# A change to a kernel

A Trainium2 kernel in raw Bass. Each change is traced through the code before it is run; then its result is given, and at the end why.

## The inputs

From the reference program:

~~~python
D_MODEL = 1024
BATCH = 1
SEQ = 2048
DEPTH = 1
CHUNK = 64
Q_BLOCK = 128
A_HEADS = 4
A_DH = D_MODEL // 16
B_HEADS = 8
B_DH = D_MODEL // 16
IDX_HEADS = 16
IDX_DH = 64
TOPK_MAX = 256
D_FF = 4 * D_MODEL
EPS = 1e-6
D_MIX = A_HEADS * 2 * A_DH + B_HEADS * B_DH
IN_SIZES = (A_HEADS * 2 * A_DH, A_HEADS * 2 * A_DH, A_HEADS * 2 * A_DH,
            B_HEADS * B_DH, B_DH, B_DH,
            IDX_HEADS * IDX_DH, IDX_DH, IDX_HEADS)
N_IN = sum(IN_SIZES)
kernel_name = "hybrid_diffattn_dsa_adaln_block"
_drawn_inputs = setup_inputs
def setup_inputs(seed: int = 0) -> dict:
    key = jax.random.key(seed)
    ks = jax.random.split(key, 16)
    nrm = jax.random.normal
    f32 = jnp.float32
    return {
        "x": nrm(ks[0], (BATCH, SEQ, D_MODEL), f32),
        "c": nrm(ks[1], (BATCH, D_MODEL), f32),
        "norm1_g": 1.0 + 0.02 * nrm(ks[2], (DEPTH, D_MODEL), f32),
        "norm2_g": 1.0 + 0.02 * nrm(ks[3], (DEPTH, D_MODEL), f32),
        "w_ada": nrm(ks[4], (DEPTH, D_MODEL, 6 * D_MODEL), f32) * D_MODEL ** -0.5,
        "b_ada": 0.02 * nrm(ks[5], (DEPTH, 6 * D_MODEL), f32),
        "w_in": nrm(ks[6], (DEPTH, D_MODEL, N_IN), f32) * D_MODEL ** -0.5,
        "lam_q1": 0.1 * nrm(ks[7], (DEPTH, A_DH), f32),
        "lam_k1": 0.1 * nrm(ks[8], (DEPTH, A_DH), f32),
        "lam_q2": 0.1 * nrm(ks[9], (DEPTH, A_DH), f32),
        "lam_k2": 0.1 * nrm(ks[10], (DEPTH, A_DH), f32),
        "subln_g": 1.0 + 0.02 * nrm(ks[11], (DEPTH, 2 * A_DH), f32),
        "w_out": nrm(ks[12], (DEPTH, D_MIX, D_MODEL), f32) * D_MIX ** -0.5,
        "w_ff1": nrm(ks[13], (DEPTH, D_MODEL, D_FF), f32) * D_MODEL ** -0.5,
        "w_ff2": nrm(ks[14], (DEPTH, D_FF, D_MODEL), f32) * D_FF ** -0.5,
        "final_g": 1.0 + 0.02 * nrm(ks[15], (D_MODEL,), f32),
    }
def setup_inputs(seed=0):
    import zlib
    import numpy as np
    out = dict(_drawn_inputs(seed))
    spreads = {}
    factors = {'norm2_g': 10.555,
     'lam_q1': 37.576,
     'lam_k1': 59.432,
     'lam_q2': 33.307,
     'lam_k2': 53.107,
     'subln_g': 7.725,
     'final_g': 7.947}
    for name, (base, spread) in spreads.items():
        noise = np.random.default_rng([zlib.crc32(name.encode()), seed]).standard_normal(out[name].shape)
        drawn = base * np.exp(spread * noise) if base else spread * noise
        out[name] = __import__('jax').numpy.asarray(drawn.astype(out[name].dtype))
    for name, factor in factors.items():
        out[name] = (out[name] * factor).astype(out[name].dtype)
    return out
~~~

## The kernel

This version passes the check below. Parts that the changes do not touch are left out, as marked.

~~~python
import math
from contextlib import ExitStack
import concourse.bass as bass
from concourse import mybir
F32 = mybir.dt.float32
F32R = mybir.dt.float32r
I32 = mybir.dt.int32
U8 = mybir.dt.uint8
ALU = mybir.AluOpType
ACT = mybir.ActivationFunctionType
AX = mybir.AxisListType
P = 128
SEQ = 2048
DM = 1024
KT = DM // P
FF = 4 * DM
NB = SEQ // P
GT = 512
NG = SEQ // GT
# ... lines 20 to 24 left out
R_AQ, R_AK, R_AV, R_BQ, R_BK, R_BV, R_IQ, R_IK, R_IW = 0, 512, 1024, 1536, 2048, 2112, 2176, 3200, 3264
TOPK = min(256, SEQ // 4)
# ... lines 27 to 33 left out
SHIFT_EXP = -12.0 * math.log(2.0)
def bc(ap, n=P):
    return ap.partition_broadcast(n)
class Scratch:
    def __init__(self, nc):
        def t(name, shape):
            return nc.dram_tensor("dram_" + name, shape, F32, kind="Internal").ap()
        self.proj_hi = t("proj_hi", [CT * P, SEQ])
        self.proj_lo = t("proj_lo", [CT * P, SEQ])
# ... lines 43 to 50 stand in the diff
            return ctx.enter_context(nc.sbuf_tensor(name, shape, dt))
        self.ident = sb("ident", [P, P])
        self.cols = sb("cols", [P, 4, KT])
        self.neg_lam = sb("neg_lam", [P, 1])
def modulation(nc, keep, scr, c, norm1_g, norm2_g, w_ada, b_ada, lam_q1, lam_k1, lam_q2, lam_k2):
    EC = 6 * DM // GT
    w_view = w_ada[0].rearrange("(p k) e -> p k e", k=KT)
    with ExitStack() as ctx:
        def sb(name, shape, dt=F32):
            return ctx.enter_context(nc.sbuf_tensor(name, shape, dt))
        def sem(name):
            return ctx.enter_context(nc.semaphore(name))
        WB = 3
        w = sb("ada_w", [P, WB, KT, GT])
        bias = sb("ada_bias", [P, 6 * DM])
        mod = sb("ada_mod", [P, 6, DM])
        gn = sb("ada_gn", [P, 2, DM])
        rows = sb("ada_rows", [P, 2, DM])
# ... lines 69 to 92 left out
        with nc.Block() as block:
            @block.sync
            def _(sp):
# ... lines 96 to 107 left out
                sp.dma_start(scr.gates[0:1, :], mod[0:1, 2, :]).then_inc(s_gate, 16)
                sp.dma_start(scr.gates[1:2, :], mod[0:1, 5, :]).then_inc(s_gate, 16)
# ... lines 110 to 117 left out
            def _(act):
                act.wait_ge(s_in, 16 * 5)
                nc.scalar.activation(ecol[:], ccol[:], ACT.Exp, scale=-1.0).then_inc(s_exp, 1)
# ... lines 121 to 123 left out
            def _(dve):
# ... lines 125 to 137 left out
                for n in range(2):
                    nc.vector.tensor_tensor_reduce(out=lamj[:], in0=lamt[:, 2 * n, :], in1=lamt[:, 2 * n + 1, :],
                                                   scale=1.0, scalar=0.0, op0=ALU.mult, op1=ALU.add,
# ... lines 141 to 151 left out
                for n, m in enumerate((1, 4)):
                    nc.vector.scalar_tensor_tensor(out=rows[:, n, :], in0=mod[:, m, :], scalar=1.0, in1=gn[:, n, :],
# ... lines 154 to 157 left out
            def _(pe):
# ... lines 159 to 168 left out
                for a, row in enumerate((rows[0:1, 0, :], mod[0:1, 0, :], rows[0:1, 1, :], mod[0:1, 3, :])):
                    for k in range(KT):
                        mm = nc.tensor.matmul(cps[:, a * KT + k:a * KT + k + 1], row[:, k * P:(k + 1) * P],
                                              ones[0:1, 0:1], start=True, stop=True)
                mm.then_inc(s_cps, 1)
def projection(nc, keep, scr, x, w_in):
# ... lines 175 to 177 left out
    EV = 4
    with ExitStack() as ctx:
        def sb(name, shape, dt=F32):
            return ctx.enter_context(nc.sbuf_tensor(name, shape, dt))
        def sem(name):
            return ctx.enter_context(nc.semaphore(name))
        ht_hi = sb("ht_hi", [P, KT, SEQ], F32R)
        ht_lo = sb("ht_lo", [P, KT, SEQ], F32R)
        xt = sb("xt", [P, TG, DM])
        junk = sb("junk", [P, DM])
        ss = sb("ss", [P, NB])
        rstd = sb("rstd", [P, NB])
        u = sb("u", [P, 2, GT])
        w_raw = sb("w_raw", [P, 2, KT, P])
        w_hi = sb("w_hi", [P, 2, KT, P], F32R)
        w_lo = sb("w_lo", [P, 2, KT, P], F32R)
# ... lines 194 to 199 stand in the diff
        s_ss = sem("s_sum_squares")
        s_var = sem("s_variance")
        s_std = sem("s_std")
        s_rstd = sem("s_rstd")
        s_xn = sem("s_x_normed")
        s_tp = sem("s_x_transposed")
        s_u = sem("s_h")
        s_hh = sem("s_h_hi")
        s_hl = sem("s_h_lo")
        s_w = [sem(f"s_w_in{n}") for n in range(2)]
        s_whi = sem("s_w_hi")
        s_wlo = sem("s_w_lo")
        s_mm = sem("s_products")
        s_ehi = sem("s_evac_hi")
# ... lines 214 to 219 stand in the diff
        with nc.Block() as block:
            @block.gpsimd
            def _(pool):
                for t in range(2):
                    pool.dma_start(w_raw[:, t], w_view[:, :, t * P:(t + 1) * P]).then_inc(s_w[t], 16)
                with pool.Fori(1, CT // 2 - 1) as pair:
                    for t in range(2):
                        pool.wait_ge(s_whi, 2 * pair + t - 1)
                        pool.wait_ge(s_wlo, 2 * pair + t - 1)
                        pool.dma_start(w_raw[:, t], w_view[:, :, bass.ds(pair * (2 * P) + t * P, P)]).then_inc(s_w[t], 16)
                for t in range(2):
                    cols = P if t == 0 else LAST_COLS
                    tile = CT - 2 + t
                    pool.wait_ge(s_whi, tile - 1)
                    pool.wait_ge(s_wlo, tile - 1)
# ... lines 235 to 242 stand in the diff
            def _(sp):
                for g in range(NG):
                    if g:
                        sp.wait_ge(s_tp, KT * g)
                    sp.dma_start(xt[:], x_view[g]).then_inc(s_x, 16)
                    for n in (2 * g, 2 * g + 1):
# ... lines 249 to 257 stand in the diff
            def _(act):
                def split_w(t, n):
                    act.wait_ge(s_w[t], 16 * n)
                    return nc.scalar.activation(w_hi[:, t], w_raw[:, t], ACT.Copy)
                def evac(n, tile, done, reuse):
# ... lines 263 to 271 stand in the diff
                        if g or t:
                            act.wait_ge(s_ss, g * TG + t)
                        nc.scalar.activation(junk[:], xt[:, t, :], ACT.Square,
                                             accum_out=ss[:, g * TG + t:g * TG + t + 1]).then_inc(s_ss, 1)
                    act.wait_ge(s_var, g + 1)
                    cols = slice(g * TG, (g + 1) * TG)
                    nc.scalar.activation(rstd[:, cols], rstd[:, cols], ACT.Sqrt).then_inc(s_std, 1)
# ... lines 279 to 293 stand in the diff
                            split_w(0, pair + 2).then_inc(s_whi, 1)
                split_w(0, 2).then_inc(s_whi, 1)
                with act.Fori(1, CT // 2 - 1) as pair:
                    units(pair, False)
# ... lines 298 to 311 stand in the diff
                dve.wait_ge(s_v, 1)
                for h in range(A_HEADS):
                    nc.vector.memset(scale[:, R_AQ // P + h:R_AQ // P + h + 1], DH ** -0.5 / SLOPE_A[h])
                for h in range(B_HEADS):
                    t, r = R_BQ // P + h // 2, DH * (h % 2)
                    nc.vector.memset(scale[r:r + DH, t:t + 1], DH ** -0.5 / SLOPE_B[h])
                nc.vector.memset(scale[DH:P, CT - 1:CT], IW_SCALE).then_inc(s_sc, 1)
                dve.wait_ge(s_sc, 1)
                for g in range(NG):
                    cols = slice(g * TG, (g + 1) * TG)
                    dve.wait_ge(s_ss, (g + 1) * TG)
                    nc.vector.tensor_scalar(rstd[:, cols], ss[:, cols], 1.0 / DM, EPS, ALU.mult, ALU.add).then_inc(s_var, 1)
# ... lines 324 to 326 left out
                    for t in range(TG):
                        nc.vector.tensor_scalar(xt[:, t, :], xt[:, t, :], rstd[:, g * TG + t:g * TG + t + 1], None,
                                                ALU.mult).then_inc(s_xn, 1)
                    if g == 0:
                        for t in range(2):
                            split_w(t, t + 1)
                    for k in range(KT + 1):
                        n = g * KT + k
                        if k < KT:
                            dve.wait_ge(s_tp, n + 1)
                            if n >= 2:
                                dve.wait_ge(s_hh, n - 1)
                                dve.wait_ge(s_hl, n - 1)
                            nc.vector.tensor_scalar(u[:, k % 2, :], tps[:, k % 4, :], keep.cols[:, 0, k:k + 1],
                                                    keep.cols[:, 1, k:k + 1], ALU.mult, ALU.add).then_inc(s_u, 1)
                        if k:
                            dve.wait_ge(s_hh, n)
                            nc.vector.tensor_tensor(ht_lo[:, k - 1, g * GT:(g + 1) * GT], u[:, (k - 1) % 2, :],
# ... lines 345 to 359 stand in the diff
            @block.tensor
            def _(pe):
                def unit(n, t, g):
                    i = 0
                    for k in range(KT):
                        for a, b in ((w_hi, ht_hi), (w_hi, ht_lo), (w_lo, ht_hi)):
                            mm = nc.tensor.matmul(ps[:, n % 4, :], a[:, t, k, :], b[:, k, g * GT:(g + 1) * GT],
                                                  start=(i == 0), stop=(i == 3 * KT - 1))
                            i += 1
                    mm.then_inc(s_mm, 1)
                for g in range(NG):
                    pe.wait_ge(s_xn, TG * (g + 1))
# ... lines 372 to 379 left out
                    pe.wait_ge(s_hl, KT * (g + 1))
                    pe.wait_ge(s_wlo, 2)
                    for n in (2 * g, 2 * g + 1):
                        if n >= 4:
                            pe.wait_ge(s_elo, n - 3)
                        unit(n, first[n][1], g)
                with pe.Fori(1, CT // 2) as pair:
                    for n in range(U):
                        t, g = n // NG, n % NG
                        if g == 0:
                            pe.wait_ge(s_wlo, pair * 2 + t + 1)
                        pe.wait_ge(s_elo, pair * U + n - 3)
                        unit(n, t, g)
def values(nc, keep, scr, va, vb, iw):
    TG = GT // P
    with ExitStack() as ctx:
        def sb(name, shape, dt=F32):
            return ctx.enter_context(nc.sbuf_tensor(name, shape, dt))
        def sem(name):
            return ctx.enter_context(nc.semaphore(name))
# ... lines 400 to 409 left out
        with nc.Block() as block:
            @block.sync
            def _(sp):
                for g in range(NG):
                    if g >= 2:
                        sp.wait_ge(s_mm, (g - 1) * TG)
                    for part, src in enumerate((scr.proj_hi, scr.proj_lo)):
                        tok = slice(g * GT, (g + 1) * GT)
                        sp.dma_start(av[:, g % 2, part].bitcast(F32),
                                     src[R_AV:R_AV + 512, tok].rearrange("(c p) t -> p c t", p=P)).then_inc(s_in[g % 2], 16)
                        sp.dma_start(bw[:, g % 2, part, 0].bitcast(F32), src[R_BV:R_BV + DH, tok]).then_inc(s_in[g % 2], 16)
                        sp.dma_start(bw[0:I_HEADS, g % 2, part, 1].bitcast(F32),
                                     src[R_IW:R_IW + I_HEADS, tok]).then_inc(s_in[g % 2], 16)
            @block.scalar
            def _(act):
                nc.scalar.activation(ident_r[:], keep.ident[:], ACT.Copy).then_inc(s_id, 1)
                for n in range(NB):
# ... lines 427 to 429 left out
            def _(dve):
                for n in range(NB):
# ... lines 432 to 435 left out
            def _(pe):
                pe.wait_ge(s_id, 1)
                for n in range(NB):
# ... lines 439 to 444 left out
                    tok = slice(t * P, (t + 1) * P)
                    first = True
                    for c in range(4):
                        for part in range(2):
                            nc.tensor.matmul(ps[:, n % 4, c * P:(c + 1) * P], av[:, g % 2, part, c, tok], ident_r[:],
                                             start=first, stop=part == 1, skip_group_check=True)
                            first = False
                    first = True
                    for what, rows in ((0, DH), (1, I_HEADS)):
                        for part in range(2):
                            mm = nc.tensor.matmul(ps2[:, n % 4, what * DH:what * DH + rows],
                                                  bw[0:rows, g % 2, part, what, tok], ident_r[0:rows, 0:rows],
                                                  start=first, stop=part == 1, skip_group_check=True)
                            first = False
                    mm.then_inc(s_mm, 1)
def output(nc, keep, scr, x, subln_g, w_out):
    with ExitStack() as ctx:
        def sb(name, shape, dt=F32):
            return ctx.enter_context(nc.sbuf_tensor(name, shape, dt))
        def sem(name):
            return ctx.enter_context(nc.semaphore(name))
        wo_raw = sb("wo_raw", [P, 2, DM])
        wo_hi = sb("wo_hi", [P, KT, DM], F32R)
        wo_lo = sb("wo_lo", [P, KT, DM], F32R)
        g1 = sb("g1", [P, DM])
        gcol = sb("gcol", [P, 2])
        mix = sb("mix", [P, 2, DM])
        sq = sb("sq", [P, 4, P])
        st = sb("st", [P, 10, 4])
        xin = sb("xin", [P, 2, DM])
        x1 = sb("x1", [P, 2, DM])
        xn = sb("xn", [P, DM])
        junk = sb("junk2", [P, DM])
        ss = sb("ss2", [P, 4])
        ut = sb("ut", [P, 2, DM])
        mt_hi = sb("mt_hi", [P, KT, P], F32R)
        mt_lo = sb("mt_lo", [P, KT, P], F32R)
        h_hi = sb("h_hi", [P, 2, KT, P], F32R)
        h_lo = sb("h_lo", [P, 2, KT, P], F32R)
        mps = ctx.enter_context(nc.psum_tensor("mps", [P, DM], F32))
        hps = ctx.enter_context(nc.psum_tensor("hps", [P, DM], F32))
        ops = ctx.enter_context(nc.psum_tensor("ops", [P, 2, DM], F32))
# ... lines 487 to 504 left out
        s_xn = sem("s_x1_normed")
# ... lines 506 to 508 left out
        s_hl = sem("s_h2_lo")
        s_so = [sem(f"s_out_stored{n}") for n in range(2)]
        with nc.Block() as block:
            @block.sync
            def _(sp):
                sp.dma_start(g1[:], bc(scr.gates[0])).then_inc(s_c, 16)
                sp.dma_start(gcol[:, 0:1], subln_g[0].rearrange("(p o) -> p o", o=1)).then_inc(s_c, 16)
                for k in range(KT):
                    if k >= 2:
                        sp.wait_ge(s_wl, k - 1)
                    sp.dma_start(wo_raw[:, k % 2, :], w_out[0, k * P:(k + 1) * P, :]).then_inc(s_w[k % 2], 16)
# ... lines 520 to 541 stand in the diff
            def _(act):
                for k in range(KT):
                    act.wait_ge(s_w[k % 2], 16 * (k // 2 + 1))
                    nc.scalar.activation(wo_hi[:, k, :], wo_raw[:, k % 2, :], ACT.Copy).then_inc(s_wh, 1)
                def tile(i, slot, first):
                    act.wait_ge(s_q, i + 1)
                    nc.scalar.activation(st[:, 6:8, :], st[:, 4:6, :], ACT.Sqrt).then_inc(s_r, 1)
                    act.wait_ge(s_mu, i + 1)
                    if not first:
# ... lines 551 to 558 left out
                    nc.scalar.activation(h_hi[:, slot], ut[:, 1, :].rearrange("p (k t) -> p k t", k=KT), ACT.Copy).then_inc(s_hh, 1)
                def store_free(eng, i, slot):
                    if isinstance(i, int):
                        if i >= 2:
                            eng.wait_ge(s_so[slot], 48 * (i // 2))
                    else:
                        eng.wait_ge(s_so[slot], (i - slot) * 24)
                tile(0, 0, True)
                tile(1, 1, False)
                with act.Fori(1, NB // 2) as pair:
# ... lines 569 to 571 left out
            def _(dve):
# ... lines 573 to 580 left out
                def tile(i, slot, first):
# ... lines 582 to 609 left out
                    if not first:
                        dve.wait_ge(s_ml, i)
                    then(nc.vector.tensor_scalar(ut[:, 0, 0:512], mps[:, 0:512], gcol[:, 1:2], None, ALU.mult))
                    nc.vector.tensor_copy(ut[:, 0, 512:DM], mps[:, 512:DM]).then_inc(s_mu, 1)
# ... lines 614 to 617 left out
                    if isinstance(i, int):
                        if i >= 2:
                            dve.wait_ge(s_so[slot], 48 * (i // 2))
                    else:
                        dve.wait_ge(s_so[slot], (i - slot) * 24)
# ... lines 623 to 625 left out
                    nc.vector.tensor_scalar(ss[:, 1:2], ss[:, 0:1], 1.0 / DM, EPS, ALU.mult, ALU.add).then_inc(s_var, 1)
                    dve.wait_ge(s_std, i + 1)
                    then(nc.vector.reciprocal(ss[:, 3:4], ss[:, 2:3]))
                    if not first:
                        dve.wait_ge(s_ht, i)
                    nc.vector.tensor_scalar(xn[:], x1[:, slot], ss[:, 3:4], None, ALU.mult).then_inc(s_xn, 1)
                    dve.wait_ge(s_ht, i + 1)
                    if not first:
                        dve.wait_ge(s_hl, i)
# ... lines 635 to 640 left out
                    nc.vector.tensor_tensor(h_lo[:, slot], ut[:, 1, :].rearrange("p (k t) -> p k t", k=KT),
                                            h_hi[:, slot].bitcast(F32), ALU.subtract).then_inc(s_hl, 1)
# ... lines 643 to 645 left out
                with dve.Fori(1, NB // 2) as pair:
# ... lines 647 to 649 left out
            def _(pe):
                pe.wait_ge(s_wl, KT)
                def tile(i, slot, first):
                    pe.wait_ge(s_m, i + 1)
                    if not first:
# ... lines 655 to 661 left out
                    for half in range(2):
                        n = 0
                        for k in range(KT):
                            for a, b in ((mt_hi, wo_hi), (mt_hi, wo_lo), (mt_lo, wo_hi)):
                                mm = nc.tensor.matmul(ops[:, slot, half * 512:(half + 1) * 512], a[:, k, :],
                                                      b[:, k, half * 512:(half + 1) * 512],
# ... lines 668 to 670 left out
                    pe.wait_ge(s_xn, i + 1)
                    if not first:
# ... lines 673 to 678 left out
                with pe.Fori(1, NB // 2) as pair:
                    for slot in range(2):
                        tile(pair * 2 + slot, slot, False)
def mlp(nc, keep, scr, w_ff1, w_ff2, final_g, out):
    HALF = SEQ // 2
    HT = HALF // P
    FC = 2 * P
    NF = FC // P
    CH = FF // FC
    UN = NF * (HALF // GT)
    w1_view = w_ff1[0].rearrange("(k p) f -> p k f", p=P)
    with ExitStack() as ctx:
        def sb(name, shape, dt=F32):
            return ctx.enter_context(nc.sbuf_tensor(name, shape, dt))
        def sem(name):
            return ctx.enter_context(nc.semaphore(name))
        h_hi = sb("m_h_hi", [P, KT, HALF], F32R)
        h_lo = sb("m_h_lo", [P, KT, HALF], F32R)
        total = sb("total", [P, HT, DM])
# ... lines 698 to 700 left out
        w2_raw = sb("w2_raw", [P, NF, DM])
        w2_hi = sb("w2_hi", [P, NF, DM], F32R)
        w2_lo = sb("w2_lo", [P, NF, DM], F32R)
        relu = sb("relu", [P, 2, GT])
        sqr = sb("sqr", [P, 2, GT])
        a_hi = sb("a_hi", [P, 2, NF, HALF], F32R)
        a_lo = sb("a_lo", [P, 2, NF, HALF], F32R)
# ... lines 708 to 713 left out
        p2 = ctx.enter_context(nc.psum_tensor("p2", [P, 2, DM], F32))
        s_h = sem("s_h_in")
# ... lines 716 to 730 left out
        s_x = sem("s_x1_in")
        s_v = sem("s_dve_chain3")
        s_ss = sem("s_out_squares")
        s_var = sem("s_out_variance")
        s_std = sem("s_out_std")
        s_fin = sem("s_out_tile")
        s_o = sem("s_out_stored3")
        s_x1_used = sem("s_x1_used")
# ... lines 739 to 751 stand in the diff
                for half in range(2):
# ... lines 753 to 769 stand in the diff
                    sp.dma_start(fg, bc(final_g)).then_inc(s_g, 16)
                    for t in range(HT):
                        n = half * HT + t
                        row = n * P
                        if t:
                            sp.wait_ge(s_x1_used, n)
                        sp.dma_start(x1, scr.x1[row:row + P, :]).then_inc(s_x, 16)
                        if t:
                            sp.wait_ge(s_fin, n)
                            sp.dma_start(out[0, row - P:row, :], total[:, t - 1, :]).then_inc(s_o, 16)
                    sp.wait_ge(s_fin, (half + 1) * HT)
                    sp.dma_start(out[0, row:row + P, :], total[:, HT - 1, :]).then_inc(s_o, 16)
                sp.wait_ge(s_o, 16 * NB)
            @block.scalar
            def _(act):
# ... lines 785 to 789 left out
                def split2(n):
                    act.wait_ge(s_w2, 16 * (n + 1))
                    if not (isinstance(n, int) and n == 0):
                        act.wait_ge(s_m2, n * HT)
                    nc.scalar.activation(w2_hi[:], w2_raw[:], ACT.Copy).then_inc(s_w2h, 1)
                def hidden(n, slot):
                    if not (isinstance(n, int) and n < 2):
                        act.wait_ge(s_m2, (n - 1) * HT)
# ... lines 798 to 808 left out
                for half in range(2):
                    n0 = half * CH
# ... lines 811 to 814 left out
                    with act.Fori(0, (CH - 2) // 2) as pair:
# ... lines 816 to 819 left out
                    hidden(n0 + CH - 1, 1)
                    split2(n0 + CH - 1)
                    for t in range(HT):
                        m = half * HT + t
# ... lines 824 to 828 left out
            def _(dve):
# ... lines 830 to 840 left out
                def hidden(n, slot):
                    for u in range(UN + 1):
# ... lines 843 to 849 left out
                        if u:
                            v = u - 1
                            dve.wait_ge(s_ah, n * UN + v + 1)
                            tok = slice((v % 2) * GT, (v % 2 + 1) * GT)
                            nc.vector.tensor_tensor(a_lo[:, slot, v // 2, tok], sqr[:, v % 2, :],
                                                    a_hi[:, slot, v // 2, tok].bitcast(F32), ALU.subtract).then_inc(s_al, 1)
                def add(n):
                    for t in range(HT):
                        dve.wait_ge(s_m2, n * HT + t + 1)
                        if isinstance(n, int) and n % CH == 0:
                            dve.wait_ge(s_z, n // CH + 1)
                        else:
                            dve.wait_ge(s_t, (n - 1) * HT + t + 1)
                        nc.vector.tensor_tensor(total[:, t, :], p2[:, t % 2, :], total[:, t, :], ALU.add).then_inc(s_t, 1)
                for half in range(2):
                    n0 = half * CH
                    if half:
                        dve.wait_ge(s_o, 16 * HT)
# ... lines 868 to 880 left out
                    with dve.Fori(1, (CH - 2) // 2) as pair:
# ... lines 882 to 886 left out
                    hidden(n0 + CH - 1, 1)
                    add(n0 + CH - 2)
                    split2(n0 + CH - 1)
                    add(n0 + CH - 1)
                    dve.wait_ge(s_g, 32 * (half + 1))
                    for t in range(HT):
                        m = half * HT + t
                        dve.wait_ge(s_t, half * CH * HT + (CH - 1) * HT + t + 1)
# ... lines 895 to 898 left out
                        nc.vector.tensor_scalar(ss[:, 1:2], ss[:, 0:1], 1.0 / DM, EPS, ALU.mult, ALU.add).then_inc(s_var, 1)
# ... lines 900 to 904 left out
            def _(pe):
                def first(n):
                    pe.wait_ge(s_w1l, n + 1)
                    for u in range(UN):
# ... lines 909 to 912 left out
                        for k in range(KT):
                            for a, b in ((w1_hi, h_hi), (w1_hi, h_lo), (w1_lo, h_hi)):
# ... lines 915 to 918 left out
                def second(n, slot):
                    pe.wait_ge(s_w2l, n + 1)
                    pe.wait_ge(s_al, n * UN + UN)
                    for t in range(HT):
                        if not (isinstance(n, int) and n == 0 and t < 2):
                            pe.wait_ge(s_t, n * HT + t - 1)
                        for d in range(DM // GT):
                            i = 0
                            for f in range(NF):
                                for a, b in ((a_hi, w2_hi), (a_hi, w2_lo), (a_lo, w2_hi)):
                                    mm = nc.tensor.matmul(p2[:, t % 2, d * GT:(d + 1) * GT],
                                                          a[:, slot, f, t * P:(t + 1) * P], b[:, f, d * GT:(d + 1) * GT],
                                                          start=i == 0, stop=i == 3 * NF - 1)
                                    i += 1
# ... lines 933 to 939 stand in the diff
                    with pe.Fori(0, (CH - 2) // 2) as pair:
                        for i in range(2):
                            first(pair * 2 + (n0 + i + 2))
                            second(pair * 2 + (n0 + i + 1), (i + 1) % 2)
                    second(n0 + CH - 1, 1)
SCH = 1024
ROUNDS_PER_GROUP = TOPK_ROUNDS // 6
class Job:
# ... lines 948 to 958 left out
def attention_plan():
# ... lines 960 to 981 left out
    for i in range(NB):
        nxt = i + 1
        if 2 <= nxt < NB:
# ... lines 985 to 993 left out
        for g in range(6):
# ... lines 995 to 999 left out
            if not 2 <= nxt < NB:
                rounds = []
            front, exps = [], []
            for hh in range(2):
                n = take("head")
                group.heads.append(n)
                for part in range(1 if sparse else 2):
                    m = (2 * (g % 2) + hh) if sparse else 2 * hh + part
                    head = 2 * (g - 2) + hh if sparse else 2 * g + hh
                    hm = take("hm")
                    front += scores(i, "sparse" if sparse else ("map1", "map2")[part], head, m, unit=unit,
# ... lines 1011 to 1013 left out
                    if hh == 1 and part == 0 and not sparse:
# ... lines 1015 to 1017 left out
                    exps.append(Job("exp", group=group, hm=hm, head=head, n_head=n, length=P * (i + 1),
                                    what="sparse" if sparse else ("map1", "map2")[part]))
            half = len(rounds) // 2
            front += rounds[:half] + exps + rounds[half:]
# ... lines 1022 to 1025 left out
            if g == 5 and 2 <= nxt < NB:
# ... lines 1027 to 1029 left out
            for k in range(0, group.tiles, 2):
                turns.append(Job("turn", group=group, first=k, tiles=min(2, group.tiles - k)))
            pvs = [Job("pv", group=group, first=t.first, tiles=t.tiles, of=t, last=t is turns[-1]) for t in turns]
# ... lines 1033 to 1067 left out
def attention(nc, keep, scr, va, vb, iw):
# ... lines 1069 to 1072 left out
    for job in plan:
        if job.kind == "score" and job.unit > seen:
            seen = job.unit
            row = {"index": R_IQ, "sparse": R_BQ, "map1": R_AQ}[job.what]
            head = job.head * (2 if job.what == "map1" else 1)
            units.append([row + head * DH, job.block, 0])
        if job.kind == "score":
            units[job.unit][2] = job.n + 1
    with ExitStack() as ctx:
        def sb(name, shape, dt=F32):
            return ctx.enter_context(nc.sbuf_tensor(name, shape, dt))
        def sem(name):
            return ctx.enter_context(nc.semaphore(name))
        ka = sb("ka", [P, 2 * A_HEADS, SEQ], F32R)
        kb = sb("kb", [P, SEQ], F32R)
        ki = sb("ki", [P, SEQ], F32R)
        q_hi = sb("q_hi", [P, QU, 4, P], F32R)
        q_lo = sb("q_lo", [P, QU, 4, P], F32R)
        table = sb("table", [P, SEQ])
        rank = sb("rank", [P, 2, SEQ])
        probs = sb("probs", [P, 4, SEQ])
        second = sb("second", [P, SEQ])
# ... lines 1095 to 1097 left out
        below = sb("below", [P, SEQ], U8)
        tie = sb("tie", [P, SEQ], U8)
# ... lines 1100 to 1125 left out
        with nc.Block() as block:
            @block.sync
            def _(sp):
                def load_unit(n):
                    row, b, _ = units[n]
                    if n >= QU:
                        sp.wait_ge(s_qk, units[n - QU][2])
                    for dst, src in ((q_hi, scr.proj_hi), (q_lo, scr.proj_lo)):
                        view = src[row:row + 4 * DH, b * P:(b + 1) * P].rearrange("(m p) q -> p m q", p=DH)
                        for r in range(2):
                            sp.dma_start(dst[r * DH:(r + 1) * DH, n % QU].bitcast(F32), view).then_inc(s_q[n % QU], 16)
                load_unit(0)
                for hm in range(2 * A_HEADS):
                    for r, src in enumerate((scr.proj_hi, scr.proj_lo)):
                        sp.dma_start(ka[r * DH:(r + 1) * DH, hm].bitcast(F32),
                                     src[R_AK + hm * DH:R_AK + (hm + 1) * DH, :]).then_inc(s_k, 16)
                for dst, row in ((kb, R_BK), (ki, R_IK)):
                    for r, src in enumerate((scr.proj_hi, scr.proj_lo)):
                        sp.dma_start(dst[r * DH:(r + 1) * DH].bitcast(F32), src[row:row + DH, :]).then_inc(s_k, 16)
# ... lines 1145 to 1147 left out
            def _(pool):
                nc.gpsimd.iota(second[:].bitcast(I32), pattern=[[1, SEQ]], base=P - SEQ - (P - 1),
# ... lines 1150 to 1153 left out
                for g in groups:
# ... lines 1155 to 1160 left out
                    pool.dma_start(scr.mix[g.block * P:(g.block + 1) * P, col:col + width],
# ... lines 1162 to 1165 left out
            def _(pe):
                pe.wait_ge(s_k, 16 * 20)
                unit = -1
                for job in plan:
                    if job.kind == "score":
# ... lines 1171 to 1176 left out
                        if keys is None:
# ... lines 1178 to 1185 left out
                    elif job.kind == "turn":
                        g = job.group
                        if job.first == 0:
# ... lines 1189 to 1194 left out
                        for kk in range(job.tiles):
                            for hh in range(2):
                                tr = nc.tensor.transpose(tps[:, job.turn % 2, (2 * kk + hh) * P:(2 * kk + hh + 1) * P],
                                                         probs[:, g.heads[hh] % 4,
                                                               (job.first + kk) * P:(job.first + kk + 1) * P],
                                                         keep.ident[:])
                        tr.then_inc(s_t, 1)
                    elif job.kind == "pv":
                        g = job.group
                        pe.wait_ge(s_te, job.of.turn + 1)
                        if job.first == 0 and g.n >= 2:
                            pe.wait_ge(s_oe, g.n - 1)
                        slot = job.of.pv % 2
                        for kk in range(job.tiles):
                            kt = job.first + kk
# ... lines 1210 to 1231 left out
            def _(act):
                for job in plan:
# ... lines 1234 to 1237 left out
                    elif job.kind == "exp":
                        act.wait_ge(s_negm, job.hm + 1)
                        row = second[:, 0:job.length] if job.what == "map2" else probs[:, job.n_head % 4, 0:job.length]
                        slope = (SLOPE_B if job.what == "sparse" else SLOPE_A)[job.head]
                        nc.scalar.activation(row, row, ACT.Exp, bias=stat[:, job.hm % 8, 2:3], scale=slope,
# ... lines 1243 to 1250 left out
                    elif job.kind == "out":
# ... lines 1252 to 1255 left out
                        else:
# ... lines 1257 to 1259 left out
                            for hh in range(2):
                                o = nc.scalar.activation(mixst[:, g.n % 2, hh * P:(hh + 1) * P],
                                                         ops[:, g.n % 2, hh * P:(hh + 1) * P], ACT.Copy,
                                                         scale=rinv[:, g.heads[hh] % 8:g.heads[hh] % 8 + 1])
                            o.then_inc(s_oe, 1)
                    elif job.kind == "back":
# ... lines 1266 to 1270 left out
                        for hh in range(2):
                            o = nc.scalar.activation(mixst[:, g.n % 2, hh * DH:(hh + 1) * DH],
                                                     tps[:, job.turn % 2, hh * DH:(hh + 1) * DH], ACT.Copy,
                                                     scale=rinv[:, g.heads[hh] % 8:g.heads[hh] % 8 + 1])
                        o.then_inc(s_te, 1)
            @block.vector
            def _(dve):
# ... lines 1278 to 1289 left out
                then(nc.vector.tensor_tensor(table[:, SEQ - P:SEQ], table[:, SEQ - P:SEQ], probs[:, 1, 0:P], ALU.min))
                then(nc.vector.memset(table[0:DH, SEQ - DH:SEQ], -BIG))
# ... lines 1292 to 1295 left out
                for job in plan:
                    if job.kind in ("start", "round", "mask"):
                        length = P * (job.block + 1)
                    if job.kind == "score" and job.what == "index":
                        dve.wait_ge(s_relu, job.relu + 1)
                        got = sps[:, job.n % 2, 0:job.width]
                        dst = rank[:, job.block % 2, job.c * SCH:job.c * SCH + job.width]
                        w = iw[:, job.block, job.head:job.head + 1]
                        if job.head == 0:
                            nc.vector.tensor_scalar(dst, got, w, None, ALU.mult).then_inc(s_sf, 1)
                        else:
                            dve.wait_ge(s_sf, job.n - job.chunks + 1)
                            nc.vector.scalar_tensor_tensor(out=dst, in0=got, scalar=w, in1=dst,
                                                           op0=ALU.mult, op1=ALU.add).then_inc(s_sf, 1)
                        index_last = job.n
                    elif job.kind == "score":
                        dve.wait_ge(s_qk, job.n + 1)
                        row = second if job.what == "map2" else probs[:, job.n_head % 4, :]
# ... lines 1314 to 1321 left out
                        else:
                            a = SEQ - P * (job.block + 1) + job.c * SCH
# ... lines 1324 to 1326 left out
                        nc.vector.tensor_tensor_reduce(out=row[:, job.c * SCH:job.c * SCH + job.width],
                                                       in0=sps[:, job.n % 2, 0:job.width], in1=add, scale=1.0,
# ... lines 1329 to 1353 left out
                    elif job.kind == "start":
                        dve.wait_ge(s_sf, index_last + 1)
                        row = rank[:, job.block % 2, 0:length]
                        then(nc.vector.tensor_reduce(col(TK_G), row, AX.X, ALU.max))
                        then(nc.vector.tensor_reduce(col(TK_N), row, AX.X, ALU.min))
# ... lines 1359 to 1364 left out
                        nc.vector.memset(row[0:DH, length - DH:length], -BIG)
                        then(nc.vector.tensor_scalar(steps[:], powers[:], col(TK_R), None, ALU.mult))
                    elif job.kind == "round":
                        row = rank[:, job.block % 2, 0:length]
                        then(nc.vector.tensor_scalar(below[:, 0:length], row, col(TK_T), None, ALU.is_ge, ALU.add,
# ... lines 1370 to 1373 left out
                    elif job.kind == "mask":
                        row = rank[:, job.block % 2, 0:length]
# ... lines 1376 to 1381 left out
                        then(nc.vector.tensor_scalar(under, row, col(TK_HI), None, ALU.is_lt, ALU.add,
                                                     accum_out=col(TK_N)))
                        nc.vector.tensor_scalar(col(TK_NEED), col(TK_N), float(TOPK - length), None, ALU.add)
                        then(nc.vector.scalar_tensor_tensor(out=tied, in0=row, scalar=col(TK_LO), in1=under,
                                                            op0=ALU.is_ge, op1=ALU.mult))
                        then(nc.vector.tensor_tensor_scan(out=row, data0=tied, data1=tied, initial=0.0,
                                                          op0=ALU.add, op1=ALU.max))
                        then(nc.vector.scalar_tensor_tensor(out=tied, in0=row, scalar=col(TK_NEED), in1=tied,
                                                            op0=ALU.is_le, op1=ALU.mult))
                        then(nc.vector.tensor_tensor(under, under, tied, ALU.subtract))
                        then(nc.vector.scalar_tensor_tensor(out=row, in0=under, scalar=-BIG,
                                                            in1=table[:, SEQ - length:SEQ], op0=ALU.mult, op1=ALU.min))
def hybrid_block(nc, x, c, norm1_g, norm2_g, w_ada, b_ada, w_in, lam_q1, lam_k1, lam_q2, lam_k2,
                 subln_g, w_out, w_ff1, w_ff2, final_g, out):
    scr = Scratch(nc)
    with ExitStack() as ctx:
        keep = Keep(nc, ctx)
        modulation(nc, keep, scr, c, norm1_g, norm2_g, w_ada, b_ada, lam_q1, lam_k1, lam_q2, lam_k2)
        projection(nc, keep, scr, x, w_in)
        with ExitStack() as inner:
            va = inner.enter_context(nc.sbuf_tensor("va", [P, NB, 512], F32))
            vb = inner.enter_context(nc.sbuf_tensor("vb", [P, NB, DH], F32))
            iw = inner.enter_context(nc.sbuf_tensor("iw", [P, NB, I_HEADS], F32))
            values(nc, keep, scr, va, vb, iw)
            attention(nc, keep, scr, va, vb, iw)
        output(nc, keep, scr, x, subln_g, w_out)
        mlp(nc, keep, scr, w_ff1, w_ff2, final_g, out)
_INS = ["x", "c", "norm1_g", "norm2_g", "w_ada", "b_ada", "w_in", "lam_q1", "lam_k1", "lam_q2", "lam_k2",
        "subln_g", "w_out", "w_ff1", "w_ff2", "final_g"]
def kernel(**inputs):
# ... lines 1412 to 1420 left out
    args.append(nc.dram_tensor("out_0", (1, SEQ, DM), F32, kind="ExternalOutput").ap())
# ... lines 1422 to 1424 left out
~~~

## The check

Each version is built for the chip and then run in the instruction-level simulator with its race detector on. The run must end, and the outputs must be finite and agree with the reference within bounds. A version can fail by a data race, a semaphore race, a deadlock, NaN or inf, wrong values, a read of memory that it has not written, or a refusal by the build. The simulator fills memory that was never written with NaN and refuses most reads of bytes that still belong to an earlier tile. The race detector takes semaphore waits and drains, with what follows from them, as order. Queue order serves between TensorE's matmuls and transposes, except in the row-tile case below; on another engine it does not order a compute instruction's write after an earlier compute instruction's read, whatever the distance. It also counts as data races, when nothing orders them, two engines on one PSUM bank and 32-partition quadrant, reads included; two matmuls from different row tiles of one tiling mode into one bank and quadrant; and two Pool instructions in which different Q7 cores both read or both write the same 16 partitions, the cores being counted from each operand's start partition. A wait on an engine's compute instruction covers its earlier compute instructions. Most reads of SBUF or PSUM bytes last written under another tensor's name are refused, padding included.

## Change 1, to the kernel above

~~~diff
--- before.py
+++ after.py
@@ -43,8 +43,8 @@
         self.gates = t("gates", [2, DM])
         self.mix = t("mix", [SEQ, DM])
         self.x1 = t("x1", [SEQ, DM])
-        self.h2_hi = t("h2_hi", [P, KT, SEQ])
-        self.h2_lo = t("h2_lo", [P, KT, SEQ])
+        self.h2_hi = t("h2_hi", [SEQ, DM])
+        self.h2_lo = t("h2_lo", [SEQ, DM])
 class Keep:
     def __init__(self, nc, ctx):
         def sb(name, shape, dt=F32):
@@ -194,6 +194,7 @@
         ev_hi = sb("ev_hi", [P, EV, GT], F32R)
         ev_lo = sb("ev_lo", [P, EV, GT], F32R)
         scale = sb("scale", [P, CT])
+        cur = sb("cur_scale", [P, 2])
         tps = ctx.enter_context(nc.psum_tensor("tps", [P, 4, GT], F32))
         ps = ctx.enter_context(nc.psum_tensor("ps", [P, 4, GT], F32))
         s_x = sem("s_x_in")
@@ -214,6 +215,7 @@
         s_elo = sem("s_evac_lo")
         s_st = [sem(f"s_stored{n}") for n in range(EV)]
         s_sc = sem("s_scales")
+        s_cur = sem("s_cur_scale")
         s_v = sem("s_dve_step1")
         first = [(g, t) for g in range(NG) for t in range(2)]
         U = 2 * NG
@@ -235,8 +237,8 @@
                     pool.dma_start(w_raw[:, t, :, 0:cols],
                                    w_view[:, :, tile * P:tile * P + cols]).then_inc(s_w[t], 16)
             def store(sp, n, row, col, done):
-                for part, dst, s in ((ev_hi, scr.proj_hi, s_ehi), (ev_lo, scr.proj_lo, s_elo)):
-                    sp.wait_ge(s, done)
+                sp.wait_ge(s_elo, done)
+                for part, dst in ((ev_hi, scr.proj_hi), (ev_lo, scr.proj_lo)):
                     rows = bass.ds(row, P)
                     sp.dma_start(dst[rows, col:col + GT], part[:, n % EV, :].bitcast(F32)).then_inc(s_st[n % EV], 16)
             @block.sync
@@ -249,9 +251,9 @@
                         store(sp, n, first[n][1] * P, first[n][0] * GT, n + 1)
                 with sp.Fori(1, CT // 2) as pair:
                     rows = [sp.snap(pair * (2 * P) + t * P) for t in range(2)]
+                    done = [sp.snap(pair * U + n + 1) for n in range(U)]
                     for n in range(U):
-                        t, g = n // NG, n % NG
-                        store(sp, n, rows[t], g * GT, pair * U + n + 1)
+                        store(sp, n, rows[n // NG], n % NG * GT, done[n])
                 for n in range(EV):
                     sp.wait_ge(s_st[n], 32 * (CT * NG // EV))
             @block.scalar
@@ -263,9 +265,8 @@
                     act.wait_ge(s_mm, done)
                     if reuse is not None:
                         act.wait_ge(s_st[n % EV], reuse)
-                    act.wait_ge(s_sc, 1)
                     nc.scalar.activation(ev_hi[:, n % EV, :], ps[:, n % 4, :], ACT.Copy,
-                                         scale=scale[:, bass.ds(tile, 1)]).then_inc(s_ehi, 1)
+                                         scale=cur[:, tile:tile + 1]).then_inc(s_ehi, 1)
                 for g in range(NG):
                     act.wait_ge(s_x, 16 * (g + 1))
                     for t in range(TG):
@@ -279,15 +280,17 @@
                     if g == 0:
                         for t in range(2):
                             split_w(t, 1).then_inc(s_whi, 1)
-                        act.wait_ge(s_sc, 1)
+                        act.wait_ge(s_cur, 2)
                     for k in range(KT):
                         act.wait_ge(s_u, g * KT + k + 1)
                         nc.scalar.activation(ht_hi[:, k, g * GT:(g + 1) * GT], u[:, k % 2, :], ACT.Copy).then_inc(s_hh, 1)
                     for n in (2 * g, 2 * g + 1):
-                        evac(n, first[n][1], n + 1, 32 * (n // EV) if n >= EV else None)
+                        evac(n, n % 2, n + 1, 32 * (n // EV) if n >= EV else None)
                 def units(pair, last):
                     for n in range(U):
-                        evac(n, pair * 2 + n // NG, pair * U + n + 1, pair * (U // EV * 32) + (n // EV) * 32)
+                        if n % NG == 0:
+                            act.wait_ge(s_cur, pair * 2 + n // NG + 1)
+                        evac(n, n // NG, pair * U + n + 1, pair * (U // EV * 32) + (n // EV) * 32)
                         if n == 0:
                             split_w(1, pair + 1).then_inc(s_whi, 1)
                         if n == NG and not last:
@@ -298,14 +301,18 @@
                 units(CT // 2 - 1, True)
             @block.vector
             def _(dve):
-                def split_w(t, hi):
+                def split_w(t, hi, done=None):
                     dve.wait_ge(s_whi, hi)
                     nc.vector.tensor_tensor(w_lo[:, t], w_raw[:, t], w_hi[:, t].bitcast(F32),
                                             ALU.subtract).then_inc(s_wlo, 1)
+                    if done is not None:
+                        dve.wait_ge(s_elo, done)
+                    nc.vector.tensor_copy(cur[:, t:t + 1], scale[:, bass.ds(hi - 1, 1)]).then_inc(s_cur, 1)
+                    dve.wait_ge(s_cur, hi)
                 def evac(n, tile, done):
                     dve.wait_ge(s_ehi, done)
                     nc.vector.scalar_tensor_tensor(out=ev_lo[:, n % EV, :], in0=ps[:, n % 4, :],
-                                                   scalar=scale[:, bass.ds(tile, 1)],
+                                                   scalar=cur[:, tile:tile + 1],
                                                    in1=ev_hi[:, n % EV, :].bitcast(F32),
                                                    op0=ALU.mult, op1=ALU.subtract).then_inc(s_elo, 1)
                 nc.vector.memset(scale[:], 1.0).then_inc(s_v, 1)
@@ -345,15 +352,15 @@
                                                     ht_hi[:, k - 1, g * GT:(g + 1) * GT].bitcast(F32),
                                                     ALU.subtract).then_inc(s_hl, 1)
                     for n in (2 * g, 2 * g + 1):
-                        evac(n, first[n][1], n + 1)
+                        evac(n, n % 2, n + 1)
                 def units(pair, last):
                     for n in range(U):
-                        evac(n, pair * 2 + n // NG, pair * U + n + 1)
+                        evac(n, n // NG, pair * U + n + 1)
                         if n == 0:
-                            split_w(1, pair * 2 + 2)
+                            split_w(1, pair * 2 + 2, pair * U + 1)
                         if n == NG and not last:
-                            split_w(0, pair * 2 + 3)
-                split_w(0, 3)
+                            split_w(0, pair * 2 + 3, pair * U + NG + 1)
+                split_w(0, 3, U)
                 with dve.Fori(1, CT // 2 - 1) as pair:
                     units(pair, False)
                 units(CT // 2 - 1, True)
@@ -520,22 +527,23 @@
                 def load(slot, row):
                     sp.dma_start(mix[:, slot], scr.mix[bass.ds(row, P), :]).then_inc(s_in[slot], 16)
                     sp.dma_start(xin[:, slot], x[0, bass.ds(row, P), :]).then_inc(s_in[slot], 16)
-                def store(slot, i, row):
-                    sp.wait_ge(s_xn, i + 1)
+                def store(slot, done, row):
+                    sp.wait_ge(s_xn, done)
                     sp.dma_start(scr.x1[bass.ds(row, P), :], x1[:, slot]).then_inc(s_so[slot], 16)
-                    sp.wait_ge(s_hl, i + 1)
-                    sp.dma_start(scr.h2_hi[:, :, bass.ds(row, P)], h_hi[:, slot].bitcast(F32)).then_inc(s_so[slot], 16)
-                    sp.dma_start(scr.h2_lo[:, :, bass.ds(row, P)], h_lo[:, slot].bitcast(F32)).then_inc(s_so[slot], 16)
+                    sp.wait_ge(s_hl, done)
+                    sp.dma_start(scr.h2_hi[bass.ds(row, P), :], h_hi[:, slot].rearrange("p k t -> p (k t)").bitcast(F32)).then_inc(s_so[slot], 16)
+                    sp.dma_start(scr.h2_lo[bass.ds(row, P), :], h_lo[:, slot].rearrange("p k t -> p (k t)").bitcast(F32)).then_inc(s_so[slot], 16)
                 for i in range(2):
                     load(i, i * P)
                 with sp.Fori(0, NB // 2 - 1) as pair:
                     for slot in range(2):
                         row = sp.snap(pair * (2 * P) + slot * P)
                         ahead = sp.snap(pair * (2 * P) + (slot + 2) * P)
-                        store(slot, pair * 2 + slot, row)
+                        done = sp.snap(pair * 2 + slot + 1)
+                        store(slot, done, row)
                         load(slot, ahead)
                 for slot in range(2):
-                    store(slot, NB - 2 + slot, (NB - 2 + slot) * P)
+                    store(slot, NB - 1 + slot, (NB - 2 + slot) * P)
                 for slot in range(2):
                     sp.wait_ge(s_so[slot], 48 * (NB // 2))
             @block.scalar
@@ -739,13 +747,11 @@
         with nc.Block() as block:
             @block.sync
             def _(sp):
-                def load_w1(half, c, at):
-                    n = half * CH + c
+                def load_w1(n, at):
                     if not (isinstance(n, int) and n == 0):
                         sp.wait_ge(s_w1l, n)
                     sp.dma_start(w1_raw[:], w1_view[:, :, bass.ds(at, FC)]).then_inc(s_w1, 16)
-                def load_w2(half, c, at):
-                    n = half * CH + c
+                def load_w2(n, at):
                     if not (isinstance(n, int) and n == 0):
                         sp.wait_ge(s_w2l, n)
                     sp.dma_start(w2_raw[:], w_ff2[0, bass.ds(at, FC), :].rearrange("(f p) d -> p f d", p=P)).then_inc(s_w2, 16)
@@ -753,17 +759,19 @@
                     if half:
                         sp.wait_ge(s_m1, CH * UN)
                         sp.wait_ge(s_o, 16 * HT)
-                    tok = slice(half * HALF, (half + 1) * HALF)
-                    for k in range(KT):
-                        sp.dma_start(h_hi[:, k].bitcast(F32), scr.h2_hi[:, k, tok]).then_inc(s_h, 16)
-                        sp.dma_start(h_lo[:, k].bitcast(F32), scr.h2_lo[:, k, tok]).then_inc(s_h, 16)
-                        if k == 0:
-                            load_w1(half, 0, 0)
-                            load_w2(half, 0, 0)
+                    for t in range(HT):
+                        row = half * HALF + t * P
+                        for dst, src in ((h_hi, scr.h2_hi), (h_lo, scr.h2_lo)):
+                            sp.dma_start(dst[:, :, t * P:(t + 1) * P].bitcast(F32),
+                                         src[row:row + P, :].rearrange("p (k t) -> p k t", k=KT)).then_inc(s_h, 16)
+                        if t == 0:
+                            load_w1(half * CH, 0)
+                            load_w2(half * CH, 0)
                     with sp.Fori(1, CH) as c:
                         at = sp.snap(c * FC)
-                        load_w1(half, c, at)
-                        load_w2(half, c, at)
+                        n = sp.snap(c + half * CH)
+                        load_w1(n, at)
+                        load_w2(n, at)
                     sp.wait_ge(s_w1l, (half + 1) * CH)
                     sp.wait_ge(s_w2l, (half + 1) * CH)
                     sp.dma_start(g2, bc(scr.gates[1])).then_inc(s_g, 16)
@@ -933,7 +941,7 @@
                         mm.then_inc(s_m2, 1)
                 for half in range(2):
                     n0 = half * CH
-                    pe.wait_ge(s_h, 32 * KT * (half + 1))
+                    pe.wait_ge(s_h, 32 * HT * (half + 1))
                     first(n0)
                     first(n0 + 1)
                     second(n0, 0)
~~~

### Trace

1. The diff in order.
 - Scratch: `h2_hi`, `h2_lo` go from `[P, KT, SEQ]` to `[SEQ, DM]`.
 - Projection allocations: `cur` `[P, 2]` and semaphore `s_cur` are new.
 - Projection `store`: one `s_elo` wait replaces the waits on `s_ehi` and `s_elo`. Counts are snapped before the loop body.
 - ACT `evac`: the scale comes from `cur[:, tile:tile+1]`, the `s_sc` waits go, and `s_cur` waits come.
 - DVE `split_w`: copies a column of `scale` into `cur`. DVE `evac` reads `cur`.
 - Output `store`: takes `done` and writes the h2 rows flat.
 - MLP: `load_w1` and `load_w2` take `n`. The h2 load runs per token tile, and PE waits `32 * HT`.

2. Constants. N_IN = 1536 + 512 + 64 + 64 + 1024 + 64 + 16 = 3280, so there are 26 column tiles. `range(2)` tiles are peeled first, and `Fori(1, CT // 2 - 1)` covers pairs 1 to 11. Pair 12 is unrolled. U = 8, NG = 4, EV = 4.

3. Can the store read `ev_hi` before ACT has written it, now that the `s_ehi` wait is gone? `sp.wait_ge(s_elo, done)` is met by DVE's instruction for unit done-1. That instruction was preceded by `dve.wait_ge(s_ehi, done)`, so the ACT write is ordered through DVE. Unit 0 waits elo 1, which follows ehi 1. Pair 1, n=3 waits 12, and pair 12, n=7 waits 104. Each store still posts 2 x 16 on `s_st[n % 4]`, so ACT's reuse values 32 * (n // EV) stand, as does the final 32 * 26.

4. Is the first write of `cur` sound? DVE writes `scale` by memset, waits `s_v`, finishes the column memsets with `s_sc`, and waits it before the g loop. At g == 0, `split_w(0, 1)` copies scale column 0 and brings `s_cur` to 1. `split_w(1, 2)` copies column 1 and brings it to 2. Each then waits its own increment, which matters because the Trainium skill (VectorE, the DRAIN section) says that the DRAIN does not make a same-engine read after write safe. ACT waits `s_cur` 2 before its first `evac`. `first[n][1]` equals n % 2, so the column named is that of the right tile.

5. Does that ACT wait close a cycle? ACT issues both `split_w(t, 1).then_inc(s_whi, 1)` before it. DVE's `split_w` calls wait for s_whi 1 and 2 and nothing later from ACT, and `done` is None there. DVE needs `s_std`, already issued by ACT, for its x scaling. No cycle.

6. Overwrite of column 0 after the peeled tiles: `split_w(0, 3, U)`. It waits s_whi 3, which ACT gives after evacs 0 to 7, then s_elo 8. DVE's own reads of `cur[:, 0]` are finished at elo 8. ACT's reads are covered by s_ehi 8, on which DVE's evac 7 waited. The copy takes scale column 2, and s_cur becomes 3. `w_lo[:, 0]` keeps its old position in the order, after the products of tile 0.

7. Pair 1 by hand.
 - ACT n=0 waits s_cur 3 and evacuates with column 0, which is tile 2. It then raises s_whi to 4.
 - DVE n=0 evacuates (elo 9), then calls `split_w(1, 4, 9)`: whi 4, elo 9, column 1 gets scale 3, cur 4. The previous readers of column 1 were units up to 7, all below ehi 9 and elo 9.
 - ACT n=1 to 3 read column 0 while DVE writes column 1. The bytes are disjoint.
 - ACT n=4 waits s_cur 4 and reads column 1, which is tile 3. It raises s_whi to 5.
 - DVE n=4 evacuates (elo 13), then calls `split_w(0, 5, 13)`: column 0 gets scale 4 and cur becomes 5. Column 0's last readers, n=3 on both engines, lie below ehi 13 and elo 13.
 - Pair 2 n=0 waits 2*2+1 = 5. The chain repeats.

8. The middle and the end. Pair 6: cur 13 at n=0, `split_w(1, 14, 49)` copies scale 13, `split_w(0, 15, 53)` copies scale 14. Pair 11 ends with cur 25 and scale column 24 in column 0. Pair 12: ACT waits 25, then 26. DVE calls `split_w(1, 26, 97)`, reading scale column 25, the last of the 26. `not last` stops the second split. No index leaves the tensor.

9. Could ACT n=4 stall on stores while DVE stalls on ACT? ACT n=4 needs the store of n=0, that is elo pair*8+1, which DVE gives before its `split_w(1, ...)`. That split needs only s_whi from ACT after n=0. ACT n=0 needs stores of the previous pair's n=4, whose elo is already given. SP reaches stores in order, each needing only elo. In the peeled part SP waits on elo 2g+2 before the next x load, and DVE's evacs of group g do not need that load. Closed.

10. Operand legality. `tensor_copy` moves one fp32 column SBUF to SBUF, with a dynamic source column at `hi - 1`. The scalar pointers in ACT and DVE become static `[P, 1]` slices of the same kind as before. The new allocation is 8 bytes. The projection stands near 193 KiB against about 208, so space is not near the edge.

11. h2 round trip. Store: partition p, block k, token t goes to row+p, column k*128+t. Load: `src[row:row+P, :]` as `p (k t) -> p k t` goes to `dst[:, :, t*P:(t+1)*P]`. Element (p, k, token) returns to `h_hi[p, k, t*128+token]`, the same place as before. Partitions stay in dim 0 on the SBUF side. All 16 row blocks are written: 0 to 13 in the Fori, 14 and 15 after it. SP ends output with `s_so` at 48 * 8 in both slots before the block closes, so the MLP reads written rows.

12. Output counts. In the loop `done` = pair*2+slot+1, the earlier i+1. The tail passes NB-1+slot = 15 and 16, against NB-2+slot+1 before: equal. Three DMAs per store keep 48 per slot.

13. MLP counts. HT = 8 = KT, so 16 loads of 16 give 256 = 32 * HT per half, and PE waits 256 and 512. Reloading waits `s_m1` at CH*UN, so first-half readers are finished. `load_w1(half * CH, 0)`: n is int 0 (no wait), then int 16 (waits 16). In the loop n = c + half*CH: 1 to 15, then 17 to 31, the same as before. A SP hang from a wrong count is thus excluded.

14. Semaphore races: `s_cur` has DVE as its only incrementer, with a DVE wait after each increment, so counts are monotone. Register use by eight snapped counts plus two rows on SP is the builder's matter, and the Trainium skill does not say how many registers there are. No printed line shows a shortage.

15. Weighing. No fault was found. The riskiest access is DVE's overwrite of `cur[:, 0]` while ACT runs ahead. It is closed by `dve.wait_ge(s_ehi, done)` in evac n=4 together with `dve.wait_ge(s_elo, done)` in `split_w`, and by ACT's `s_cur` wait before the next tile. The forecast is a pass, with small doubt left for builder limits.

Verdict before the run: it passes the check (chance of passing: 91 in 100).

### Result

The version passed the check.

## Why change 1 passed

A near version failed with a data race:

~~~text
RaceCondition: Single-core race (core 0)
WRITE(cur_scale) without proper synchronization with prior op READ(cur_scale) which is DVE instruction #145, but this WRITE is only synchronized with DVE instructions through #144.
[cut]
~~~

From that version to this one:

~~~diff
--- before.py
+++ after.py
@@ -302,8 +302,10 @@
             @block.vector
             def _(dve):
-                def split_w(t, hi):
+                def split_w(t, hi, done=None):
                     dve.wait_ge(s_whi, hi)
                     nc.vector.tensor_tensor(w_lo[:, t], w_raw[:, t], w_hi[:, t].bitcast(F32),
                                             ALU.subtract).then_inc(s_wlo, 1)
+                    if done is not None:
+                        dve.wait_ge(s_elo, done)
                     nc.vector.tensor_copy(cur[:, t:t + 1], scale[:, bass.ds(hi - 1, 1)]).then_inc(s_cur, 1)
                     dve.wait_ge(s_cur, hi)
@@ -356,8 +358,8 @@
                         evac(n, n // NG, pair * U + n + 1)
                         if n == 0:
-                            split_w(1, pair * 2 + 2)
+                            split_w(1, pair * 2 + 2, pair * U + 1)
                         if n == NG and not last:
-                            split_w(0, pair * 2 + 3)
-                split_w(0, 3)
+                            split_w(0, pair * 2 + 3, pair * U + NG + 1)
+                split_w(0, 3, U)
                 with dve.Fori(1, CT // 2 - 1) as pair:
                     units(pair, False)
~~~

The riskiest new access is DVE's rewrite of `cur[:, t:t + 1]` in `split_w`, because DVE's own `evac` reads that column as `scalar=cur[:, tile:tile + 1]`. The new `dve.wait_ge(s_elo, done)` orders it: `evac` ends in `.then_inc(s_elo, 1)`, and a wait on an engine's compute instruction covers its earlier compute instructions. The counts are 8 for `split_w(0, 3, U)`, then `pair * U + 1` and `pair * U + NG + 1`.

Without that wait, the near version reported WRITE(cur_scale) against READ(cur_scale) by DVE #145, synchronized only through #144. The pair is likely `split_w(0, 3)` against peeled unit 6, the last reader of column 0. The DVE instruction just before that evac is the last `ht_lo` subtraction. Its `s_hl` count of 32 reaches DVE again through PE, `s_mm`, ACT and `s_whi`, but nothing covers the evac itself.

The deciding rule is the check's: on DVE, queue order does not order a write after an earlier read.

ACT's reads were already covered by `dve.wait_ge(s_ehi, done)` in `evac`, and `act.wait_ge(s_cur, ...)` holds ACT for the new value. In the kernel before the change, the readers used `scale` itself, which was not rewritten during evacuation.

On a chip. No chip run of this version is shown, and a pass in the simulator leaves that open.

The trace in hindsight. Steps 6 and 7 decided it. They name DVE's own reads and the counts 8, 9 and 13, which recount correctly. Step 15 puts ACT in front as the riskiest reader, while the near version's message names a DVE read; it still cites the `s_elo` wait that closes it. Step 14 left register use by the snapped counts open, and the pass settles that the build accepts it. Step 10's space figure uses the projection's `TG`, whose line is left out.

To carry over. When a per-tile scalar is cached in a small buffer that the same DVE queue both reads and rewrites, check that each rewrite comes after a wait on the last DVE read of that column or on a later DVE compute instruction, or after an explicit drain. A wait on another engine's progress may stop one instruction short.
